# A change to a kernel

A Trainium2 kernel in raw Bass. Each change is traced through the code before it is run; then its result is given, and at the end why.

## The inputs

From the reference program:

~~~python
D_MODEL = 1024
BATCH = 1
SEQ = 512
DEPTH = 2
HEAD_DIM = 64
SB_HEADS = 8
SB_WIDTH = SB_HEADS * HEAD_DIM
SB_BLOCK = 128
LRU_WIDTH = 512
LRU_BLOCKS = 8
LRU_BLOCK_DIM = LRU_WIDTH // LRU_BLOCKS
LRU_C = 8.0
CONV_WIDTH = 4
AB_IN_WIDTH = 3 * SB_WIDTH + 2 * LRU_WIDTH
AB_MIX_WIDTH = SB_WIDTH + LRU_WIDTH
SWA_HEADS = 16
SWA_KV_HEADS = 4
SWA_GROUP = SWA_HEADS // SWA_KV_HEADS
SWA_WINDOW = 128
C_IN_WIDTH = (SWA_HEADS + 2 * SWA_KV_HEADS) * HEAD_DIM
C_MIX_WIDTH = SWA_HEADS * HEAD_DIM
ROPE_THETA = 10000.0
N_EXPERTS = 16
N_GROUPS = 4
GROUP_SIZE = N_EXPERTS // N_GROUPS
TOP_K = 2
D_FF = 512
PLE_DIM = 256
N_EVEN = (DEPTH + 1) // 2
N_ODD = DEPTH // 2
DEEPNORM_ALPHA = (2 * DEPTH) ** 0.25
DEEPNORM_BETA = (8 * DEPTH) ** -0.25
LN_EPS = 1e-5
kernel_name = "hybrid_sb_lru_swa_grouped_moe_deepnorm"
~~~

The reference program's inputs, by name, type and shape:

~~~text
x: float32 [1, 512, 1024]
p: float32 [2, 1, 512, 256]
positions: int32 [1, 512]
w_in_ab: float32 [1, 1024, 2560]
w_out_ab: float32 [1, 1024, 1024]
conv_w: float32 [1, 4, 512]
conv_b: float32 [1, 512]
lru_w_r: float32 [1, 8, 64, 64]
lru_b_r: float32 [1, 512]
lru_w_i: float32 [1, 8, 64, 64]
lru_b_i: float32 [1, 512]
lru_lambda: float32 [1, 512]
w_qkv_c: float32 [1, 1024, 1536]
w_out_c: float32 [1, 1024, 1024]
sinks_c: float32 [1, 16]
ln_mix_g: float32 [2, 1024]
ln_mix_b: float32 [2, 1024]
ln_ffn_g: float32 [2, 1024]
ln_ffn_b: float32 [2, 1024]
w_router: float32 [1024, 16]
b_router: float32 [16]
exp_w_gate: float32 [2, 16, 1024, 512]
exp_w_up: float32 [2, 16, 1024, 512]
exp_w_down: float32 [2, 16, 512, 1024]
ple_w_proj: float32 [2, 256, 1024]
ple_w_gate: float32 [2, 1024, 1024]
ple_b_gate: float32 [2, 1024]
~~~

## The kernel

This version passes the check below. Parts that the changes do not touch are left out, as marked.

~~~python
import concourse.bass as bass
from concourse import mybir
from contextlib import ExitStack
F32 = mybir.dt.float32
F32R = mybir.dt.float32r
BF16 = mybir.dt.bfloat16
I32 = mybir.dt.int32
ALU = mybir.AluOpType
ACT = mybir.ActivationFunctionType
AX = mybir.AxisListType
P = 128
D = 1024
S = 512
DEPTH = 2
NT = S // P
DC = D // P
# ... lines 17 to 19 left out
LRU = 512
LC = LRU // P
SWA_H, SWA_KV = 16, 4
GRP = SWA_H // SWA_KV
NE, NG, GS = 16, 4, 4
# ... lines 25 to 27 left out
ALPHA = (2 * DEPTH) ** 0.25
EPS = 1e-5
NEG = -1e30
SLOTS = 6
SLOT_W = DC * 512
# ... lines 33 to 46 left out
def trunk(nc, x, p, positions, w_in_ab, w_out_ab, conv_w, conv_b, lru_w_r, lru_b_r, lru_w_i,
# ... lines 48 to 50 left out
    with ExitStack() as ctx:
# ... lines 52 to 59 left out
        rounded = [nc.alloc_sbuf_tensor_at(f"rounded{k}", [P, DC, 512], F32R, offset=ring_at + k * SLOT_W * 4) for k in range(SLOTS)]
        x_high = nc.alloc_sbuf_tensor_at("x_high", [P, DC, S], F32R, offset=nc.sbuf_base - DC * S * 4)
        vec_mix = sb("vec_mix", [P, 2, D])
        w_bd = sb("w_bd", [P, 2, LC, P])
# ... lines 64 to 73 left out
        lru_p = sb("lru_p", [P, 8, LC])
        conv_p = sb("conv_p", [P, 4, LC])
        slots_bf = sb("slots_bf", [P, P], BF16)
        stri_bf = sb("stri_bf", [P, P], BF16)
        ones_bf = sb("ones_bf", [P, P], BF16)
        tok_id = sb("tok_id", [P, NT, 2], BF16)
# ... lines 80 to 91 left out
        bank = [ctx.enter_context(nc.psum_tensor(f"bank{i}", [P, 512], F32)) for i in range(8)]
        x_dram = [nc.dram_tensor(f"x_rows{i}", [S, D], F32).ap() for i in range(DEPTH)]
        y_dram = [[nc.dram_tensor(f"y_rows{i}_{w}", [NE * P, D], F32).ap() for w in range(WINDOWS)] for i in range(DEPTH)]
        def wk(at, n):
            return work[:, at:at + n]
# ... lines 97 to 100 left out
        def ple_raw(n):
            return slot(L_PLE[DEPTH - 1] + n).rearrange("p (c n) -> p c n", c=DC)
        def ring_times(n):
            return n // SLOTS + (n % SLOTS == 5)
        def proj_bank(n):
            return 2 + n % 4 if n < 16 else (5, 6, 7, 1)[n - 16]
        def slot(n):
            s = n % SLOTS
            return ring[:, s * SLOT_W:(s + 1) * SLOT_W]
        qT = wk(0, 2048).rearrange("p (c s) -> p c s", c=4)
        kT = wk(2048, 2048).rearrange("p (c s) -> p c s", c=4)
        v0 = wk(4096, 2048).rearrange("p (t n) -> p t n", t=NT)
        gr = wk(6144, 2048).rearrange("p (c s) -> p c s", c=LC)
        xr = wk(8192, 2048).rearrange("p (c s) -> p c s", c=LC)
        xc = wk(10240, 2048).rearrange("p (c s) -> p c s", c=LC)
        gi = wk(12288, 2048).rearrange("p (c s) -> p c s", c=LC)
        r_t = wk(14336, 512)
        r_d = wk(14848, 512)
        rows = work[0:36, 0:P]
        pos_row = work[32:36, P:2 * P].bitcast(I32)
        slot_i = wk(14336, P).bitcast(I32)
        turns_i = wk(14848, P).bitcast(I32).rearrange("p (t f) -> p t f", t=NT)
        zb = [wk(8192 + SEGW * i, SEGW) for i in range(3)]
        tb = [wk(12032 + SEGW * i, SEGW) for i in range(2)]
        raw = [wk(1280 * i, 1280) for i in range(2)]
        rope_a, rope_b = wk(2560, 1280), wk(3840, 1280)
        rot = [wk(5120 + 1536 * i, 1536) for i in range(2)]
        qT1 = wk(8192, 4096).rearrange("p (c s) -> p c s", c=8)
        kT1 = wk(12288, 2048).rearrange("p (c s) -> p c s", c=4)
        v1 = wk(14336, 1024).rearrange("p (t n) -> p t n", t=NT)
        sc = [wk(at, 1024).rearrange("p (h s) -> p h s", h=GRP) for at in (0, 1024, 6144)]
        pT1 = [wk(2048 + 1024 * i, 1024).rearrange("p (j n) -> p j n", j=2) for i in range(2)]
        y_sw = [wk(4096 + 1024 * i, 1024) for i in range(2)]
        vec_ffn = wk(0, 2048).rearrange("p (k n) -> p k n", k=2)
        b_ple = wk(2048, 1024)
        p_tok = wk(3072, 1024).rearrange("p (t n) -> p t n", t=NT)
        pT = wk(4096, 1024).rearrange("p (c s) -> p c s", c=2)
        xe = [wk(5120 + 1024 * i, 1024) for i in range(2)]
        xeT = [wk(7168 + 1024 * i, 1024).rearrange("p (c s) -> p c s", c=DC) for i in range(2)]
        hh = [wk(9216 + 512 * i, 512) for i in range(2)]
# ... lines 141 to 147 stand in the diff
        rsel = route[:, 0:64].rearrange("p (t e) -> p t e", t=NT)
        rwin = route[:, 64:96].bitcast(BF16).rearrange("p (t e) -> p t e", t=NT)
        wgt = route[:, 128:136].rearrange("p (k t) -> p k t", k=2)
        s_x = [sem(f"x_loaded{t}") for t in range(NT)]
        s_w0 = sem("first_weights_loaded")
        in_full = [sem(f"in_weights_loaded{k}") for k in range(5)]
        s_whi = sem("weights_high_ready")
        s_wlo = sem("weights_low_ready")
        s_xlo = sem("x_low_ready")
        s_small = sem("small_loaded")
        s_bd = sem("gates_loaded")
        s_vmix = sem("ln_mix_loaded")
        s_vffn = sem("ln_ffn_loaded")
        s_p = sem("p_loaded")
        s_posn = sem("positions_loaded")
        s_posf = sem("positions_cast")
        ring_full = [sem(f"ring_full{i}") for i in range(SLOTS)]
        s_ident = sem("ident_made")
        s_pool = sem("pool_step")
        s_const = sem("consts_made")
        s_dve = sem("dve_step")
        s_act = sem("act_step")
        tr_full = sem("transposed")
        tr_out = sem("transposed_copied")
        proj_full = sem("proj_summed")
        proj_out = sem("proj_copied")
        s_lrup = sem("lru_params_ready")
        s_conv = sem("conv_ready")
        gate_full = sem("lru_gates_summed")
        gate_out = sem("lru_gates_read")
        s_T = sem("lru_tanh_ready")
        s_u2 = sem("lru_u2_ready")
        s_sq = sem("lru_root_ready")
        s_lru = sem("lru_ready")
        z_full = sem("z_summed")
        z_out = sem("z_copied")
# ... lines 184 to 249 left out
        ov = {(i, w): [sem(f"ov_{n}_{i}_{w}") for n in ("enter", "loaded", "step", "written", "dve", "y_gathered", "x_gathered")]
              for i in range(DEPTH) for w in range(1, WINDOWS)}
# ... lines 252 to 272 left out
        def _(sp):
# ... lines 274 to 277 left out
            def last_use(n):
                for i in range(DEPTH):
# ... lines 280 to 338 left out
            for i in range(DEPTH):
# ... lines 340 to 352 left out
        def _(pe):
            mm, tr = nc.tensor.matmul, nc.tensor.transpose
# ... lines 355 to 382 left out
            def z_scores(h):
                r, c = HD * (h % 2), h // 2
                wait(pe, z_out, h)
                for kt in (0, 1, 3, 2):
                    o = SEG[kt]
                    b, o = bank[2 + o // 512], o % 512
                    last = mm(b[:, o:o + S - kt * P], kT[r:r + HD, c, kt * P:(kt + 1) * P], qT[r:r + HD, c, kt * P:S],
                              start=True, stop=True)
                last.then_inc(z_full, 1)
            for n in range(20):
                kind, j = n // 4, n % 4
                if n == 16:
                    pe.wait_ge(proj_out, 16)
                    pe.wait_ge(gate_out, 2 * LC)
# ... lines 397 to 399 left out
                pe.wait_ge(s_wlo, n + 1 if kind < 4 else 20)
# ... lines 401 to 403 left out
                hi, lo, cols = rounded[3 + kind % 2], rounded[kind % 3], slice(j * P, (j + 1) * P)
                xh, xl = x_high, rounded[5]
                for c in range(DC):
                    for k, (w, x_) in enumerate(((hi, xh), (hi, xl), (lo, xh))):
                        at_ = dict(start=c == 0 and k == 0, stop=c == DC - 1 and k == 2)
                        if kind < 4:
                            last = mm(o[:, :], w[:, c, cols], x_[:, c, :], **at_)
                        else:
                            last = mm(o[:, :], x_[:, c, cols], w[:, c, :], **at_)
                last.then_inc(proj_full, 1)
                if n in (7, 9, 11, 13):
                    c = (n - 7) // 2
                    if c == 0:
                        pe.wait_ge(s_bd, 16 * 7)
                        pe.wait_ge(s_const, 3)
                    pe.wait_ge(s_conv, c + 1)
                    for k in range(2):
                        wait(pe, gate_out, 2 * c - 1 + k)
                        mm(bank[6 + k][:, :], w_bd[:, k, c, :], xc[:, c, :], start=True, stop=True).then_inc(gate_full, 1)
            def after_sums(h):
# ... lines 424 to 426 left out
                for kt in (0, 1, 3, 2):
                    b, o = bank[5 + SEG[kt] // 512], SEG[kt] % 512
                    for k2 in range(kt, NT):
                        width = S - k2 * P
                        last = mm(b[:, o + (k2 - kt) * P:o + (k2 - kt) * P + width],
# ... lines 432 to 434 left out
            def weigh(h):
# ... lines 436 to 438 left out
                for kt in range(NT):
                    last = mm(bank[h % 2][:, kt * P:S], v0[:, kt, pair:pair + 2 * HD], zb[h % 3][:, SEG[kt]:SEG[kt] + S - kt * P],
                              start=kt == 0, stop=kt == NT - 1)
                last.then_inc(y_full, 1)
            def lru_part(K):
                t, n = divmod(K, 2)
                w = weights(L_OUT[0] + n)
                for c in range(LC):
                    mm(bank[2 + K][:, :], gr[:, c, t * P:(t + 1) * P], w[:, LC + c, :], start=c == 0, stop=False)
# ... lines 448 to 459 left out
                        lru_part(2)
                    weigh(h - 1)
            pe.wait_ge(y_out, SBH)
            def out_proj(i, t):
                for n in range(2):
                    K = 8 * i + 2 * t + n
                    w = weights(L_OUT[i] + n)
                    wait(pe, op_out, K - 3)
                    begun = i == 0 and K < 3
                    chunks = (list(range(DC)) if i == 1 else list(range(LC)) if begun else list(range(LC, DC)) + list(range(LC)))
                    for c in chunks:
                        src = gr[:, c - LC, :] if i == 0 and c >= LC else xT[:, c, :]
                        last = mm(bank[2 + K % 4][:, :], src[:, t * P:(t + 1) * P], w[:, c, :],
                                  start=c == chunks[0] and not begun, stop=c == chunks[-1])
                    last.then_inc(op_full, 1)
            def turn_normed(i, kind, t):
                pe.wait_ge(s_xln, 4 * (2 * i + kind) + t + 1)
                if i == DEPTH - 1 and kind == 1:
                    pe.wait_ge(s_xlo, 2 * NT + 2 * t)
                turn_x(t)
            def logits(i, t):
                for c in range(DC):
                    last = mm(bank[6][:, t * NE:(t + 1) * NE], xT[:, c, t * P:(t + 1) * P], w_rt[:, c, :],
                              start=c == 0, stop=c == DC - 1)
                if t == NT - 1:
                    last.then_inc(lg_full, 1)
            def out_and_turn(i):
                for t in range(NT + 2):
                    if t < NT:
                        out_proj(i, t)
                    if t >= 2:
                        xT_ready()
                        logits(i, t - 2)
                    if 1 <= t <= NT:
                        turn_normed(i, 0, t - 1)
            def table_sums(done, ready, value):
# ... lines 496 to 502 stand in the diff
                for b in range(2):
                    turn4(lambda k: p_tok[:, 2 * b + k % 2, (k // 2) * P:(k // 2 + 1) * P])
                pe.wait_ge(s_mask, i + 1)
                pe.wait_ge(tr_out, n_tr[0])
                for t in range(NT):
                    for t2 in range(t + 1):
                        mm(bank[7][:, t * NE:(t + 1) * NE], (stri_bf if t2 == t else ones_bf)[:, :], mask_bf[:, t2, :],
                           start=t2 == 0, stop=t2 == t)
                for t in range(NT):
                    last = mm(bank[7][:, NT * NE:(NT + 1) * NE], ones_bf[:, :], mask_bf[:, t, :], start=t == 0, stop=t == NT - 1)
                last.then_inc(rk_full, 1)
                table_sums(id_full, s_onehot, i + 1)
            def experts(i):
                N0 = NE * i
                L = L_MOE[i]
                def turn_xe(half, par, E):
                    b = bank[1 - half]
                    for k in range(4):
                        last = tr(b[:, k * P:(k + 1) * P], xe[par][:, 4 * half + k::DC], ident[:, :])
                    last.then_inc((xa_full, xb_full)[half], 1)
                def gate_up(par, E, n, j):
                    pe.wait_ge(xa_out, E + 1)
                    pe.wait_ge(xb_out, E + 1)
                    wait(pe, s_h, E - 1)
                    for k in range(2):
                        w = weights(n + k, j)
                        for c in range(DC):
                            last = mm(bank[2 + 2 * par + k][:, :], xeT[par][:, c, :], w[:, c, :], start=c == 0, stop=c == DC - 1)
                        last.then_inc((g_full, u_full)[k], 1)
                def turn_hidden(par, E):
                    pe.wait_ge(s_h, E + 1)
                    for k in range(FC):
                        last = tr(bank[0][:, k * P:(k + 1) * P], hh[par][:, k::FC], ident[:, :])
                    last.then_inc(ht_full, 1)
                def down(par, E, n, j, half):
                    if half == 0:
# ... lines 539 to 542 left out
                    for c in range(FC):
                        last = mm(bank[6 + half][:, :], hT[par][:, c * P:(c + 1) * P], w[:, c, half * 512:(half + 1) * 512],
# ... lines 545 to 575 left out
            def window(i, w):
# ... lines 577 to 579 left out
                with pe.Fori(0, NE) as e:
# ... lines 581 to 589 left out
                    for k in range(2):
                        for c in range(DC):
                            last = mm(bank[2 + k][:, :], xeT[0][:, c, :], slot(own + k)[:, c * 512:(c + 1) * 512], start=c == 0, stop=c == DC - 1)
# ... lines 593 to 598 left out
                    for k in range(2):
                        for c in range(FC):
                            last = mm(bank[6 + k][:, :], hT[0][:, c * P:(c + 1) * P], slot(own + 2)[:, c * D + k * 512:c * D + (k + 1) * 512],
# ... lines 602 to 604 left out
            def ple_and_turn(i):
                def gate(t, n):
# ... lines 607 to 610 left out
                    if i == DEPTH - 1:
                        pe.wait_ge(s_wlo, 20 + n + 1)
                        pe.wait_ge(s_xlo, 2 * NT + 2 * t + 2)
                        products = ((x_high, rounded[n]), (x_high, rounded[3 + n]), (rounded[2], rounded[n]))
                    else:
                        products = ((xT, w),)
                    for c in range(DC):
                        for k, (x_, w_) in enumerate(products):
                            last = mm(bank[2 + K % 4][:, :], x_[:, c, ts], w_[:, c, :], start=c == 0 and k == 0,
# ... lines 620 to 624 left out
                def embed(t, n):
# ... lines 626 to 628 left out
                    for c in range(2):
                        last = mm(bank[6 + n][:, :], pT[:, c, t * P:(t + 1) * P], w[:, c, n * 512:(n + 1) * 512],
# ... lines 631 to 637 left out
                for t in range(NT + 1):
# ... lines 639 to 646 left out
                    if i + 1 < DEPTH and t >= 1:
                        pe.wait_ge(s_px, 8 * i + 2 * t)
                        turn_x(t - 1)
            def qkv():
                xT_ready()
                for t in range(NT + 1):
                    if t < NT:
                        for n in range(3):
# ... lines 655 to 657 left out
                            for c in range(DC):
                                last = mm(bank[2 + K % 6][:, :], xT[:, c, t * P:(t + 1) * P], w[:, c, :], start=c == 0, stop=c == DC - 1)
# ... lines 660 to 664 left out
            def scores(u):
# ... lines 666 to 668 left out
                for g in (0, 2, 1, 3):
# ... lines 670 to 672 left out
                    last = mm(o, qT1[r:r + HD, h // 2, b * P:(b + 1) * P], kT1[r:r + HD, kv, lo:(b + 1) * P], start=True, stop=True)
                last.then_inc(sc_full, 1)
            def swa():
# ... lines 676 to 685 left out
                def weigh_v(u):
# ... lines 687 to 692 left out
                    for g in range(GRP):
                        for j in js:
                            last = mm(bank[6 + u % 2][:, g * HD:(g + 1) * HD], pT1[u % 2][:, j, g * P:(g + 1) * P],
# ... lines 696 to 715 left out
            for i in range(DEPTH):
# ... lines 717 to 728 left out
        def _(act):
# ... lines 730 to 744 left out
            for k, v in enumerate((conv_b, lru_b_r, lru_b_i, lru_lambda)):
                act.dma_start(rows[LC * k:LC * k + LC, :], v[0].rearrange("(c p) -> c p", p=P)).then_inc(s_small, 16)
# ... lines 747 to 749 left out
            act.wait_ge(s_const, 1)
            for k, w in enumerate((lru_w_r, lru_w_i)):
                for h in range(2):
                    act.dma_start(w_bd[h * HD:(h + 1) * HD, k, :, h * HD:(h + 1) * HD],
# ... lines 754 to 764 left out
            def high(n):
# ... lines 766 to 773 left out
                A(rounded[3 + k % 2][:, :, b], w_raw(k)[:, :, b], ACT.Copy).then_inc(s_whi, 1)
# ... lines 775 to 792 left out
            for n in range(20):
# ... lines 794 to 798 left out
                if n == 16:
                    act.wait_ge(s_u2, LC)
# ... lines 801 to 809 left out
                if n in (8, 10, 12, 14):
# ... lines 811 to 813 left out
                    act.wait_ge(gate_full, 2 * c + 1)
                    wait(act, s_u2, c)
                    A(r_t, bank[6][:, :], ACT.Tanh, scale=0.5, bias=lru_p[:, 1, c:c + 1]).then_inc(gate_out, 1)
                    act.wait_ge(gate_full, 2 * c + 2)
# ... lines 818 to 831 left out
            def moe_loads(i):
# ... lines 833 to 837 left out
                if i + 1 < DEPTH:
# ... lines 839 to 916 left out
            def ple(i):
# ... lines 918 to 920 left out
                def after(t):
                    if i + 1 < DEPTH:
# ... lines 923 to 927 left out
                if i == DEPTH - 1:
                    to = x_high
                    for n in range(2):
                        act.wait_ge(ring_full[(L_PLE[i] + n) % SLOTS], 16 * ring_times(L_PLE[i] + n))
                        A(rounded[n][:, :, :], ple_raw(n), ACT.Copy).then_inc(s_whi, 1)
# ... lines 933 to 982 left out
            for i in range(DEPTH):
# ... lines 984 to 994 left out
        def _(dve):
# ... lines 996 to 1003 left out
            def x_low(g):
# ... lines 1005 to 1007 left out
                V.tensor_tensor(rounded[5][at_], bank[(g + 1) % 2][:, :].rearrange("p (c s) -> p c s", c=4), x_high[at_].bitcast(F32),
                                ALU.subtract).then_inc(s_xlo, 1)
            def low(n):
                k, b = n // 4, slice(n % 4 * P, (n % 4 + 1) * P)
                dve.wait_ge(s_whi, n + 1)
                V.tensor_tensor(rounded[k % 3][:, :, b], w_raw(k)[:, :, b], rounded[3 + k % 2][:, :, b].bitcast(F32), ALU.subtract).then_inc(s_wlo, 1)
# ... lines 1014 to 1021 left out
            dve.wait_ge(s_const, 2)
            pos_f, frq = route[:, 0:4], band[:, 0:32]
            ang = route[:, 64:192].rearrange("p (t f) -> p t f", t=NT)
            link(V.tensor_tensor(ang, pos_f.unsqueeze(2).to_broadcast([P, NT, 32]),
                                 frq.unsqueeze(1).to_broadcast([P, NT, 32]), ALU.mult))
# ... lines 1027 to 1056 left out
            def decay(c):
# ... lines 1058 to 1063 left out
                V.scalar_tensor_tensor(gi[:, c, :], r_t, 2.0, r_t, ALU.subtract, ALU.mult).then_inc(s_u2, 1)
            for n in range(16):
                for m in split_at(n):
                    low(m)
                if 1 <= n < 1 + LC:
# ... lines 1069 to 1073 left out
            for c in range(LC):
# ... lines 1075 to 1089 left out
                last.then_inc(s_arg, 1)
            def y_copy(h):
                dve.wait_ge(y_full, h + 1)
                r = HD * (h % 2)
                V.tensor_copy(xT[r:r + HD, h // 2, :], bank[h % 2][r:r + HD, :]).then_inc(y_out, 1)
            softplus(0)
            for h in range(SBH + 1):
                if h + 1 < SBH:
                    softplus(h + 1)
                if h < SBH:
                    argument(h)
                if h >= 1:
                    y_copy(h - 1)
            def ln_stats(i, kind, t):
                for k in range(2):
                    last = V.bn_stats(st[:, t, k, :], x_tok[:, t, k * 512:(k + 1) * 512])
                link(last)
                link(V.bn_aggr(mv[:, t, :], st[:, t, :, :]))
                V.tensor_scalar(lnp[:, t, 0:1], mv[:, t, 1:2], EPS, None, ALU.add).then_inc(s_ve, 1)
            def ln_scale(i, kind, t, g, b):
                K = 4 * (2 * i + kind) + t + 1
                V.scalar_tensor_tensor(x_tok[:, t, :], x_tok[:, t, :], mv[:, t, 0:1], g, ALU.subtract, ALU.mult).then_inc(s_xc, 1)
                dve.wait_ge(s_xc, K)
                dve.wait_ge(s_rstd, K)
                V.scalar_tensor_tensor(x_tok[:, t, :], x_tok[:, t, :], lnp[:, t, 1:2], b, ALU.mult, ALU.add).then_inc(s_xln, 1)
            def add_and_norm(i):
                dve.wait_ge(s_vmix, 32 * (i + 1))
                for t in range(NT):
                    for n in range(2):
                        K = 8 * i + 2 * t + n
                        dve.wait_ge(op_full, K + 1)
                        xs = x_tok[:, t, n * 512:(n + 1) * 512]
                        last = V.scalar_tensor_tensor(xs, xs, ALPHA, bank[2 + K % 4][:, :], ALU.mult, ALU.add).then_inc(op_out, 1)
                    dve.wait_ge(op_out, 8 * i + 2 * t + 2)
                    ln_stats(i, 0, t)
                    ln_scale(i, 0, t, vec_mix[:, 0, :], vec_mix[:, 1, :])
# ... lines 1126 to 1133 stand in the diff
                link(V.tensor_copy(route[:, 192:224], bank[4][:, 0:2 * NE]))
                two = route[:, 192:224].rearrange("p (e k) -> p e k", k=2)
                return V.tensor_tensor(idx_i[:, :], two[:, :, 0], two[:, :, 1], ALU.add)
            def router(i):
                off = [14336 + 64]
                def tmp(n):
                    off[0] += n
                    return work[:, off[0] - n:off[0]]
                pr = r_probs
                te = pr.rearrange("p (t e) -> p t e", t=NT)
                gx = pr.rearrange("p (g x) -> p g x", x=GS)
                t1, c1, oh1, oh2, pr2, rk = (tmp(64) for _ in range(6))
                v3 = lambda a: a.rearrange("p (g x) -> p g x", x=GS)
                t3 = lambda a: a.rearrange("p (t e) -> p t e", t=NT)
                g1, g2, mk, gsum, geq, ohg, m1, m2 = (tmp(16) for _ in range(8))
                gm, p1, p2, den = (tmp(4) for _ in range(4))
                over = lambda a, n: a.unsqueeze(2).to_broadcast([P, a.shape[1], n])
                key = key4[:, :].unsqueeze(1).to_broadcast([P, NT * NG, GS])
                key_g = key4[:, :].unsqueeze(1).to_broadcast([P, NT, NG])
                def first_max(src3, mx, oh3, t3_, c3, mk_, n, key_):
                    link(V.tensor_reduce(mx, src3, AX.X, ALU.max))
                    link(V.tensor_tensor(t3_, src3, over(mx, n), ALU.is_equal))
                    link(V.tensor_tensor(c3, t3_, key_, ALU.mult))
                    link(V.tensor_reduce(mk_, c3, AX.X, ALU.max))
                    link(V.tensor_tensor(oh3, c3, over(mk_, n), ALU.is_equal))
                dve.wait_ge(lg_full, i + 1)
                link(V.tensor_tensor(te, bank[6][:, 0:NT * NE].rearrange("p (t e) -> p t e", t=NT),
                                     b_rt[:, :].unsqueeze(1).to_broadcast([P, NT, NE]), ALU.add))
                link(V.tensor_reduce(gm, te, AX.X, ALU.max))
                V.tensor_tensor(te, te, over(gm, NE), ALU.subtract).then_inc(s_lg, 1)
                dve.wait_ge(s_ex, i + 1)
                link(V.tensor_reduce(den, te, AX.X, ALU.add))
                link(V.reciprocal(den, den))
                link(V.tensor_tensor(te, te, over(den, NE), ALU.mult))
                first_max(gx, g1, v3(oh1), v3(t1), v3(c1), mk, GS, key)
                link(V.scalar_tensor_tensor(pr2, oh1, -4.0, pr, ALU.mult, ALU.add))
                first_max(v3(pr2), g2, v3(oh2), v3(t1), v3(c1), mk, GS, key)
                link(V.tensor_tensor(gsum, g1, g2, ALU.add))
                first_max(v3(gsum), gm, v3(ohg), v3(geq), v3(m1), p1, NG, key_g)
                V.tensor_tensor(v3(oh1), v3(oh1), over(ohg, GS), ALU.mult)
                V.tensor_tensor(m1, g1, ohg, ALU.mult)
                link(V.tensor_tensor(v3(oh2), v3(oh2), over(ohg, GS), ALU.mult))
                V.tensor_tensor(m2, g2, ohg, ALU.mult)
                V.tensor_tensor(mask_bf[:, :, :], t3(oh1), t3(oh2), ALU.add).then_inc(s_mask, 1)
                link(V.tensor_tensor(c1, oh1, oh2, ALU.add))
                dve.wait_ge(rk_full, i + 1)
                link(V.scalar_tensor_tensor(rsel, t3(bank[7][:, 0:64]), 1.0, t3(c1), ALU.add, ALU.mult))
                link(V.tensor_scalar(rsel, rsel, 1.0, None, ALU.subtract))
                one_hots(0).then_inc(s_onehot, 1)
                dve.wait_ge(id_full, i + 1)
                table().then_inc(s_idx, 1)
                link(V.tensor_copy(rk, bank[7][:, 0:64]))
                link(V.tensor_reduce(p1, v3(m1), AX.X, ALU.add))
                link(V.tensor_reduce(p2, v3(m2), AX.X, ALU.add))
                link(V.tensor_tensor(den, p1, p2, ALU.add))
                link(V.reciprocal(den, den))
                V.tensor_tensor(wgt[:, 0, :], p1, den, ALU.mult)
                link(V.tensor_tensor(wgt[:, 1, :], p2, den, ALU.mult))
                link(V.tensor_reduce(m1[:, 0:1], bank[7][:, 64:80], AX.X, ALU.max))
                V.tensor_copy(most_i[:, :], m1[:, 0:1]).then_inc(s_most, 1)
                link(V.tensor_tensor(t3(t1), t3(rk), e_base[:, :].unsqueeze(1).to_broadcast([P, NT, NE]), ALU.add))
                for w in range(1, WINDOWS):
                    link(V.tensor_scalar(pr2, rk, float(w * P), float((NE - 1) * P), ALU.is_ge, ALU.mult))
                    link(V.tensor_tensor(t1, t1, pr2, ALU.add))
                for k, oh in enumerate((oh1, oh2)):
                    link(V.tensor_tensor(pr2, t1, oh, ALU.mult))
                    link(V.tensor_reduce(p1, t3(pr2), AX.X, ALU.add))
                    link(V.tensor_copy(pos_i[:, 0, k, :], p1))
                    for w in range(1, WINDOWS):
                        link(V.tensor_scalar(p1, p1, float(-NE * P), None, ALU.add))
                        link(V.tensor_scalar(p2, p1, 0.0, float(8 * NE * P), ALU.is_lt, ALU.mult))
                        link(V.tensor_tensor(pos_i[:, w, k, :], p1, p2, ALU.add))
            def experts(i):
                N0 = NE * i
                def hT_copy(par, E):
                    dve.wait_ge(ht_full, E + 1)
                    V.tensor_copy(hT[par], bank[0][:, :]).then_inc(ht_out, 1)
                def hidden(par, E):
                    dve.wait_ge(s_th, E + 1)
                    V.scalar_tensor_tensor(th[par], th[par], 1.0, bank[2 + 2 * par][:, :], ALU.add, ALU.mult).then_inc(s_hg, 1)
                    dve.wait_ge(s_hg, E + 1)
                    dve.wait_ge(u_full, E + 1)
                    V.scalar_tensor_tensor(hh[par], th[par], 0.5, bank[3 + 2 * par][:, :], ALU.mult, ALU.mult).then_inc(s_h, 1)
                hidden(0, N0)
                with dve.Fori(0, NE // 2 - 1) as j:
                    hT_copy(0, 2 * j + N0)
                    hidden(1, 2 * j + (N0 + 1))
# ... lines 1221 to 1233 left out
                one_hots(w, link_1).then_inc(step, 1)
                dve.wait_ge(step, 2)
                table(link_2).then_inc(step, 1)
                with dve.Fori(0, NE) as e:
                    def before(name):
                        dve.wait_ge(step, e * OV + (at[name] - 1))
                    before("silu")
                    V.scalar_tensor_tensor(th[0], th[0], 1.0, bank[2][:, :], ALU.add, ALU.mult).then_inc(step, 1)
                    before("h")
                    V.scalar_tensor_tensor(hh[0], th[0], 0.5, bank[3][:, :], ALU.mult, ALU.mult).then_inc(step, 1)
                    before("hT_out")
                    V.tensor_copy(hT[0], bank[0][:, :]).then_inc(step, 1)
                dve.wait_ge(step, OV * NE + OV_ROUTE)
            def combine_and_ple(i):
                dve.wait_ge(s_vffn, 48 * (i + 1))
                def combine(t):
                    y = yg[t % 2]
                    dve.wait_ge(s_xa, NT * i + t + 1)
                    dve.wait_ge(s_yg[t % 2], 32 * (2 * i + t // 2 + 1))
                    link(V.scalar_tensor_tensor(x_tok[:, t, :], y[:, 0, :], wgt[:, 0, t:t + 1], x_tok[:, t, :], ALU.mult, ALU.add))
                    V.scalar_tensor_tensor(x_tok[:, t, :], y[:, 1, :], wgt[:, 1, t:t + 1], x_tok[:, t, :], ALU.mult, ALU.add).then_inc(s_comb, 1)
                    dve.wait_ge(s_comb, NT * i + t + 1)
                    ln_stats(i, 1, t)
                    ln_scale(i, 1, t, vec_ffn[:, 0, :], vec_ffn[:, 1, :])
                def biased(t, n):
                    K = 8 * i + 2 * t + n
                    dve.wait_ge(pg_full, K + 1)
                    wait(dve, s_px, K - 1)
                    V.tensor_tensor(gt[n], bank[2 + K % 4][:, :], b_ple[:, n * 512:(n + 1) * 512], ALU.add).then_inc(s_pg, 1)
                def gated(t, n):
                    K = 8 * i + 2 * t + n
                    dve.wait_ge(s_pt, K + 1)
                    V.scalar_tensor_tensor(gt[n], gt[n], 1.0, bank[6 + n][:, :], ALU.add, ALU.mult).then_inc(s_pp, 1)
                    dve.wait_ge(s_pp, K + 1)
                    xs = x_tok[:, t, n * 512:(n + 1) * 512]
                    return V.scalar_tensor_tensor(xs, gt[n], 0.5, xs, ALU.mult, ALU.add).then_inc(s_px, 1)
# ... lines 1270 to 1275 stand in the diff
                        for a in range(2):
                            g = TR_PLE + 2 * t + a
                            at_ = (slice(None), slice(4 * a, 4 * a + 4), slice(t * P, (t + 1) * P))
# ... lines 1279 to 1289 stand in the diff
                    biased(t, 1)
                    gated(t, 0)
                    gated(t, 1)
                    if t + 2 < NT:
                        combine(t + 2)
                        tile_low(t + 2)
            def qkv():
                dve.wait_ge(s_rope, 3)
                for t in range(NT):
                    r = raw[t % 2]
                    dve.wait_ge(qkv_out, 3 * t + 3)
                    if t >= 2:
                        dve.wait_ge(tr_full, TR_QKV + 3 * (t - 1))
                    link(V.tensor_tensor(rope_a.rearrange("p (h f) -> p h f", f=32), r.rearrange("p (h f) -> p h f", f=32),
                                         cos_t[:, t, :].unsqueeze(1).to_broadcast([P, 40, 32]), ALU.mult))
                    dve.wait_ge(s_ropeb, t + 1)
                    V.tensor_tensor(rot[t % 2][:, 0:1024], rope_a[:, 0:1024], rope_b[:, 0:1024], ALU.add)
                    kd = rot[t % 2][:, 1024:1536].rearrange("p (k two d) -> p k two d", k=SWA_KV, two=2)
                    for c in range(2):
                        last = V.tensor_tensor(kd[:, :, c, :], rope_a[:, 1024:1280].rearrange("p (k d) -> p k d", d=HD),
                                               rope_b[:, 1024:1280].rearrange("p (k d) -> p k d", d=HD), ALU.add)
                    last.then_inc(s_rot, 1)
                    dve.wait_ge(s_rot, t + 1)
            def swa():
                def softmax_in(u):
                    b, kv = divmod(u, SWA_KV)
                    lo = 0 if b else P
                    s_, m = sc[u % 3], sm[:, u % 4, :]
                    dve.wait_ge(sc_full, u + 1)
                    wait(dve, pt_full, u - 2)
                    for k in range(2):
                        src = bank[2 + 2 * (u % 2) + k][:, :].rearrange("p (h s) -> p h s", h=2)
                        last = V.scalar_tensor_tensor(s_[:, k::2, lo:], src[:, :, lo:], HD ** -0.5,
                                                      band[:, lo:].unsqueeze(1).to_broadcast([P, 2, 2 * P - lo]), ALU.mult, ALU.add)
                    last.then_inc(sc_out, 1)
                    dve.wait_ge(sc_out, u + 1)
# ... lines 1326 to 1328 left out
                    V.tensor_tensor(m[:, 12:16], sinks[:, GRP * kv:GRP * (kv + 1)], m[:, 0:4], ALU.subtract).then_inc(s_nm, 1)
                def normed(u):
# ... lines 1331 to 1338 left out
                    V.tensor_tensor(y_sw[b % 2][:, kv * 256:(kv + 1) * 256].rearrange("p (h d) -> p h d", h=GRP),
                                         bank[6 + u % 2][:, 0:256].rearrange("p (h d) -> p h d", h=GRP),
                                         m[:, 16:20].unsqueeze(2).to_broadcast([P, GRP, HD]), ALU.mult).then_inc(pv_out, 1)
# ... lines 1342 to 1348 left out
            for i in range(DEPTH):
# ... lines 1350 to 1356 left out
                combine_and_ple(i)
        @block.gpsimd
        def _(pool):
            G = nc.gpsimd
            n_seq = [0]
            def link(inst):
                inst.then_inc(s_pool, 1)
                n_seq[0] += 1
                pool.wait_ge(s_pool, n_seq[0])
            def select(ap, op, fill, base, pattern, mult):
                return G.affine_select(out=ap, in_=ap, pattern=pattern, compare_op=op, fill=fill, base=base, channel_multiplier=mult)
            link(G.memset(ident[:, :], 0.0))
            select(ident[:, :], ALU.not_equal, 1.0, 0, [[-1, P]], 1).then_inc(s_ident, 1)
            G.memset(w_bd[:, :, :, :], 0.0).then_inc(s_const, 1)
            for f in range(32):
                last = G.memset(band[:, f:f + 1], 10000.0 ** (-f / 32))
            last.then_inc(s_const, 1)
            G.memset(neg_tri[:, :], -1.0)
            G.memset(neg_ones[:, :], -1.0)
            G.memset(stri_bf[:, :], 1.0)
            G.memset(ones_bf[:, :], 1.0)
            G.memset(mhalf[:, :], -0.5)
            for k in range(4):
                G.memset(key4[:, k:k + 1], float(4 - k))
            link(G.iota(slot_i, pattern=[[1, P]], base=0, channel_multiplier=0))
            link(G.tensor_copy(slots_bf[:, :], slot_i))
            link(G.iota(slot_i[:, 0:NE], pattern=[[P, NE]], base=0, channel_multiplier=0))
            link(G.tensor_copy(e_base[:, :], slot_i[:, 0:NE]))
            link(G.iota(slot_i[:, 0:NT], pattern=[[0, NT]], base=0, channel_multiplier=1))
            link(G.tensor_copy(tok_id[:, :, 0], slot_i[:, 0:NT]))
            link(G.iota(slot_i[:, 0:NT], pattern=[[P, NT]], base=0, channel_multiplier=0))
            link(G.tensor_copy(tok_id[:, :, 1], slot_i[:, 0:NT]))
            select(neg_tri[:, :], ALU.is_ge, 0.0, 0, [[-1, P]], 1)
            select(stri_bf[:, :], ALU.is_gt, 0.0, 0, [[1, P]], -1).then_inc(s_const, 1)
            pool.wait_ge(s_rope, 2)
            link(G.memset(band[:, :], 0.0))
            link(select(band[:, :], ALU.is_ge, NEG, P, [[-1, 2 * P]], 1))
            link(select(band[:, :], ALU.is_gt, NEG, 0, [[1, 2 * P]], -1))
            G.tensor_scalar(sin_t[:, 0, :, :], sin_t[:, 1, :, :], -1.0, None, ALU.mult).then_inc(s_rope, 1)
            def mask(t, done):
                for kt in range(NT):
                    last = select(t[:, SEG[kt]:SEG[kt] + P], ALU.is_gt, 0.0, 0, [[1, P]], -1)
                last.then_inc(done, 1)
            def softplus_mask(h):
                pool.wait_ge(s_sp, h + 1)
                mask(tb[h % 2], s_spm)
            softplus_mask(0)
            for h in range(SBH):
                if h + 1 < SBH:
                    softplus_mask(h + 1)
                pool.wait_ge(s_w, h + 1)
                mask(zb[h % 3], s_wm)
            def inverse_root(i, kind, t):
                K = 4 * (2 * i + kind) + t + 1
                pool.wait_ge(s_ve, K)
                G.tensor_tensor(lnp[:, t, 1:2], lnp[:, t, 0:1], mhalf[:, :], ALU.pow).then_inc(s_rstd, 1)
            def gather(dst, rows, index, done, **bound):
                G.indirect_dma_start(dst, None, rows, bass.IndirectOffsetOnAxis(ap=index, axis=0), **bound).then_inc(done, 16)
            def experts(i):
                N0 = NE * i
                pool.wait_ge(s_idx, i + 1)
                pool.wait_ge(s_xd, 64 * (i + 1))
                for e in range(NE):
                    if e >= 2:
                        pool.wait_ge(xb_full, N0 + e - 1)
                    gather(xe[e % 2], x_dram[i], idx_i[:, e:e + 1], xe_full[e % 2])
            def window(i, w):
                _, loaded, step = ov[i, w][:3]
                for e in range(NE):
                    pool.wait_ge(step, OV * e + OV_ROUTE)
                    gather(xe[0], x_dram[i], idx_i[:, e:e + 1], ov[i, w][6])
                pool.wait_ge(step, OV * NE + OV_ROUTE)
                pool.wait_ge(ov[i, w][3], 16 * NE)
            def combine(i, most):
                for s in y_wr:
                    pool.wait_ge(s, 16 * (NE // 2) * (i + 1))
                def rows(t):
                    wait(pool, s_comb, NT * i + t - 1 if t >= 2 else 0)
                    for w in range(1, WINDOWS):
                        with pool.If(most > w * P):
                            for k in range(2):
                                gather(yg[t % 2][:, k, :], y_dram[i][w], pos_i[:, w, k, t:t + 1], ov[i, w][5],
                                       bounds_check=NE * P - 1, oob_is_err=False)
                            pool.wait_ge(ov[i, w][5], 32 * (t + 1))
                    for k in range(2):
                        gather(yg[t % 2][:, k, :], y_dram[i][0], pos_i[:, 0, k, t:t + 1], s_yg[t % 2],
# ... lines 1443 to 1448 stand in the diff
                        rows(t + 2)
            def rope():
                for t in range(NT):
                    r = raw[t % 2].rearrange("p (h two f) -> p h two f", two=2, f=32)
                    o = rope_b.rearrange("p (h two f) -> p h two f", two=2, f=32)
                    pool.wait_ge(qkv_out, 3 * t + 3)
                    wait(pool, s_rot, t)
                    for k in range(2):
                        last = G.tensor_tensor(o[:, :, k, :], r[:, :, 1 - k, :],
                                               sin_t[:, k, t, :].unsqueeze(1).to_broadcast([P, 20, 32]), ALU.mult)
                    last.then_inc(s_ropeb, 1)
            for i in range(DEPTH):
                if i == 1:
                    rope()
                for t in range(NT):
                    inverse_root(i, 0, t)
                experts(i)
                combine(i, overflow(pool, i, window))
_INS = ["x", "p", "positions", "w_in_ab", "w_out_ab", "conv_w", "conv_b", "lru_w_r", "lru_b_r", "lru_w_i",
        "lru_b_i", "lru_lambda", "w_qkv_c", "w_out_c", "sinks_c", "ln_mix_g", "ln_mix_b", "ln_ffn_g",
        "ln_ffn_b", "w_router", "b_router", "exp_w_gate", "exp_w_up", "exp_w_down", "ple_w_proj",
        "ple_w_gate", "ple_b_gate"]
def kernel(**inputs):
    import numpy as _np
    import concourse.bacc as _bacc
    from concourse import mybir as _mybir
    from concourse.bass_utils import run_bass_kernel_spmd as _run
    nc = _bacc.Bacc("TRN2", target_bir_lowering=False, num_devices=1)
    arrays, args = {}, []
    for name in _INS:
        a = _np.ascontiguousarray(inputs[name])
        arrays[f"in_{name}_dram"] = a
        args.append(nc.dram_tensor(f"in_{name}_dram", a.shape, _mybir.dt.from_np(a.dtype), kind="ExternalInput").ap())
    args.append(nc.dram_tensor("out_0_dram", (1, S, D), _mybir.dt.float32, kind="ExternalOutput").ap())
    trunk(nc, *args)
    r = _run(nc, [arrays], core_ids=[0])
    return r.results[0]["out_0_dram"]
~~~

## The check

Each version is built for the chip and then run in the instruction-level simulator with its race detector on. The run must end, and the outputs must be finite and agree with the reference within bounds. A version can fail by a data race, a semaphore race, a deadlock, NaN or inf, wrong values, a read of memory that it has not written, or a refusal by the build. The simulator fills memory that was never written with NaN and refuses most reads of bytes that still belong to an earlier tile.

## Change 1, to the kernel above

~~~diff
--- before.py
+++ after.py
@@ -141,7 +141,8 @@
         hT = [wk(10240 + 512 * i, 512) for i in range(2)]
         th = [wk(11264 + 512 * i, 512) for i in range(2)]
         yy = [wk(12288 + 1024 * i, 1024) for i in range(2)]
-        onehot = [wk(10240 + 1024 * t, 1024).bitcast(BF16).rearrange("p (e s) -> p e s", e=NE) for t in range(NT)]
+        onehot = [wk(10240 + 1024 * t, 1024).bitcast(BF16).rearrange("p (s e) -> p s e", e=NE) for t in range(NT)]
+        places = w_bd[:, :, :, :].rearrange("p k c o -> p (k c o)").bitcast(BF16).rearrange("p (s e) -> p s e", e=NE)
         yg = [wk(5120 + 2048 * i, 2048).rearrange("p (k n) -> p k n", k=2) for i in range(2)]
         gt = [wk(9216 + 512 * i, 512) for i in range(2)]
         r_probs = wk(14336, 64)
@@ -496,7 +497,7 @@
                 pe.wait_ge(ready, value)
                 for e in range(NE):
                     for t in range(NT):
-                        last = mm(bank[4][:, 2 * e:2 * e + 2], onehot[t][:, e, :], tok_id[:, t, :], start=t == 0, stop=t == NT - 1)
+                        last = mm(bank[4][:, 2 * e:2 * e + 2], onehot[t][:, :, e], tok_id[:, t, :], start=t == 0, stop=t == NT - 1)
                 last.then_inc(done, 1)
             def router(i):
                 pe.wait_ge(s_p, 16 * (i + 1))
@@ -1126,8 +1127,7 @@
             def one_hots(w, link=link):
                 link(V.tensor_scalar(rwin[:, :, :], rsel[:, :, :], float(-w * P), None, ALU.add))
                 for t in range(NT):
-                    last = V.tensor_tensor(onehot[t], rwin[:, t, :].unsqueeze(2).to_broadcast([P, NE, P]),
-                                           slots_bf[:, :].unsqueeze(1).to_broadcast([P, NE, P]), ALU.is_equal)
+                    last = V.tensor_tensor(onehot[t], places, rwin[:, t, :].unsqueeze(1).to_broadcast([P, P, NE]), ALU.is_equal)
                 return last
             def table(link=link):
                 sums = bank[4][:, 0:2 * NE].rearrange("p (e k) -> p e k", k=2)
@@ -1270,6 +1270,7 @@
                 def weights_low(n):
                     if i == DEPTH - 1:
                         dve.wait_ge(s_whi, 20 + n + 1)
+                        dve.wait_ge(s_wlo, 20 + n)
                         V.tensor_tensor(rounded[3 + n][:, :, :], ple_raw(n), rounded[n][:, :, :].bitcast(F32), ALU.subtract).then_inc(s_wlo, 1)
                 def tile_low(t):
                     if i == DEPTH - 1:
@@ -1279,11 +1280,10 @@
                             dve.wait_ge(tr_out, g + 1)
                             V.tensor_tensor(rounded[2][at_], bank[g % 2][:, :].rearrange("p (c s) -> p c s", c=4),
                                             x_high[at_].bitcast(F32), ALU.subtract).then_inc(s_xlo, 1)
-                weights_low(0)
                 combine(0)
                 tile_low(0)
+                combine(1)
                 weights_low(1)
-                combine(1)
                 tile_low(1)
                 for t in range(NT):
                     biased(t, 0)
@@ -1443,6 +1443,9 @@
                                bounds_check=NE * P - 1, oob_is_err=False)
                 rows(0)
                 rows(1)
+                if i == DEPTH - 1:
+                    pool.wait_ge(s_whi, 20 + 1)
+                    G.tensor_tensor(rounded[3][:, :, :], ple_raw(0), rounded[0][:, :, :].bitcast(F32), ALU.subtract).then_inc(s_wlo, 1)
                 for t in range(NT):
                     inverse_root(i, 1, t)
                     if t + 2 < NT:
~~~

### Trace

1. Hunks in order.
 - Hunk 1: `onehot[t]` is viewed as `p (s e) -> p s e`. A new name `places` views all of `w_bd` as BF16, [P, s, e].
 - Hunk 2: the stationary operand in `table_sums` becomes `onehot[t][:, :, e]`. It touches bank 4.
 - Hunk 3: `one_hots` compares `places` with `rwin` broadcast over s, where it had compared `slots_bf` broadcast over e.
 - Hunk 4: `weights_low(n)` adds `dve.wait_ge(s_wlo, 20 + n)`.
 - Hunk 5: `weights_low(0)` is removed, and `weights_low(1)` moves after `combine(1)`.
 - Hunk 6: the Pool engine, in the last layer, waits for `s_whi` 21, writes `rounded[3]` and increments `s_wlo`.

2. Shapes. `w_bd` is [P, 2, LC, P], which is 2*4*128 = 1024 fp32 words or 2048 BF16 elements per partition. With e = 16, s is 128. `onehot[t]` is 1024 words, likewise [P, 128, 16]. `rwin[:, t, :].unsqueeze(1).to_broadcast([P, P, NE])` is [P, 128, 16]. All three operands agree. `onehot[t][:, :, e]` has 128 columns at a step of 16 BF16 elements, with element offsets 0+e, 16+e, ..., 2032+e. The old slice had the same 128 columns contiguous. The output is still partition s, columns 2e and 2e+1 of bank 4. The layout change is consistent between writer and reader.

3. Does the strided stationary operand break a rule? Its partitions come from dim 0, and the later dim is an element step along the partition, as the Trainium skill's SBUF page requires. The addresses are multiples of 2 bytes. The accumulation flags in bank 4 are unchanged. This closes.

4. Pool handover, semaphore values. By the last PLE, `s_wlo` stands at 20 from the `low(n)` calls. Pool adds 1 to reach 21. DVE then waits for 20 + 1 = 21 before its own subtract for n = 1, which takes it to 22. PE's `gate` waits for `20 + n + 1`, so 21 for n = 0 and 22 for n = 1. Can DVE's increment satisfy PE's wait for 21 in Pool's place? No: the added DVE wait holds it until 21 exists. The order is fixed, so no semaphore race appears here.

5. Pool handover, memory. `rounded[3]` lies on ring slot 3. Could expert weights still be read from it? At the start of `combine`, Pool waits for `y_wr` at `16 * (NE // 2) * (i + 1)` on each semaphore. Those output writes follow the down products of all experts, and a window's end is covered by `pool.wait_ge(ov[i, w][3], 16 * NE)`. `ple_raw(0)` and `rounded[0]` are covered by `s_whi` 21: ACT increments it after `act.wait_ge(ring_full...)` and its copy. GpSimd reads two SBUF fp32 inputs and writes SBUF, so PSUM is untouched. `.bitcast(F32)` matches the form DVE used.

6. Could Pool wait for ever? Its wait for `s_whi` 21 stands before `inverse_root(i, 1, 0)`. DVE's `combine(0)` needs that root through `s_rstd`, so DVE blocks until Pool passes. ACT's printed line waits only for `ring_full` before `A(rounded[n]...)`. Lines 918 to 920, ahead of it, are left out. `rows(0)` and `rows(1)` precede Pool's wait and need no new DVE work, since `wait(pool, s_comb, ...)` is 0 for t < 2. After the subtract, Pool serves roots 0 and 1, so DVE leaves `combine(1)` and finds `s_wlo` at 21. No cycle is visible.

7. Who writes slot numbers under `places`? The comparison needs `places[p, s, e] = s` for every p and e. The diff adds no instruction whose output is `places`. The hunk offsets are +1, +1, 0, +1 and 0, and each follows from the previous hunk's net line count, so no further net change in lines is missing between them. The printed writers of the bytes are `G.memset(w_bd[:, :, :, :], 0.0)` and ACT's DMAs of `lru_w_r` and `lru_w_i` into `w_bd[h * HD:(h + 1) * HD, k, :, h * HD:(h + 1) * HD]`. `slots_bf` is still filled by `G.tensor_copy(slots_bf[:, :], slot_i)`, but `one_hots` no longer reads it. At the first router, `places` therefore holds the two 16-bit halves of the LRU gate weights, plus zeros in the off-diagonal blocks.

8. First trip, w = 0, t = 0, partition 0. `rwin` is the token's rank in each chosen expert and -1 elsewhere. The words with o = 0..63 are weights, and those with o = 64..127 are zero. BF16 index 128..255 of the first 128-word row is zero, so s = 8..15 is zero for all 16 e. A token of rank 0 for an expert yields 1 at s = 8..15, then at s = 24..31, and so on. It should yield 1 only at s = 0. A middle case: a token of rank 5 should match at s = 5, but the cells hold weight halves or 0.0, so it matches none, barring a chance bit pattern. The last slot, s = 127, holds zero for partitions 0..63, so a rank-0 token there matches it instead of one of rank 127.

9. Consequence. `table_sums` yields the rank-0 token's id in about half the slots and 0 in most others. `idx_i` then makes `xe` gather the wrong rows. `combine` still fetches by `pos_i`, computed from the true ranks, so a token of rank 5 receives the expert output of some other row. Nearly all tokens get a wrong MoE contribution in both layers.

10. Might another failure come earlier? The bytes of `places` are written, so no unwritten read occurs. The weight DMAs are ordered before DVE through PE's `s_bd` wait, `gate_full` and ACT's chain to the attention work. Index sums are single token ids apart from rare chance matches, so they stay mostly below 512. Low halves of fp32 weights can be NaN patterns as BF16, but an equality test gives 0 or 1 from them, so the NaN would stop at the input.

11. Weighing. The Pool handover, the semaphore order and the strided operand hold on the printed lines. The missing fill of `places` is certain on every schedule and corrupts the slot table from the first router on. The forecast is finite, wrong output. A finiteness check on the comparison's inputs is the lesser possibility.

Verdict before the run: it gives wrong values (chance of passing: 3 in 100).

### Result

The version produced NaN or inf.

~~~text
NonfiniteError: w_bd has 262 nan elements, 0.099945068359375%
~~~

## Trying a fix

Step 7 found the missing fill; step 10 misjudged its symptom. The 262 nan elements are 0.0999% of 128 × 2048 = 262144, the BF16 elements of `w_bd` read through `places`. The new `one_hots` operand sets it off. Slot numbers must be written after the gate products.

~~~diff
--- before.py
+++ after.py
@@ -1157,4 +1157,8 @@
                     link(V.tensor_reduce(mk_, c3, AX.X, ALU.max))
                     link(V.tensor_tensor(oh3, c3, over(mk_, n), ALU.is_equal))
+                if i == 0:
+                    dve.wait_ge(s_const, 3)
+                    dve.wait_ge(gate_full, 2 * LC)
+                    V.tensor_copy(places, slots_bf[:, :].unsqueeze(2).to_broadcast([P, P, NE]))
                 dve.wait_ge(lg_full, i + 1)
                 link(V.tensor_tensor(te, bank[6][:, 0:NT * NE].rearrange("p (t e) -> p t e", t=NT),
~~~

The copy overwrites all 2048 BF16 elements with s, exact up to 127. `gate_full` at 8 puts it after PE's last read of `w_bd`, and `s_const` at 3 after the fill of `slots_bf`. Linked DVE steps follow before `one_hots`, and no semaphore count changes. A later use of `w_bd` in a left-out line, or a fault in the Pool subtraction hidden until now, remains the risk; both look unlikely. Chance of passing: 86 in 100.

The patched version passed the check.

The run confirms the missing fill and clears the subtraction on Pool that the forecast named as a risk; the patched version was not run on a chip. The patch cures the fault, because `places` now holds slot numbers before `one_hots`. It keeps the whole change and adds only two DVE waits and one DVE copy in the first router. The waits on `s_const` and `gate_full` were not tested apart. No other printed place needs mending.

## Why change 1 failed

An operand must hold, when it is read, the values that the computation needs under that view; that rule comes from the code, and the stop on NaN from the message. Before the change the comparison read `slots_bf`, which Pool had filled. A chip would be harmed: zeros and weight halves are not slot numbers, so expert rows are gathered wrongly (not run).

The trace in hindsight. Steps 7 to 9 reached the missing fill; step 10 chose the wrong symptom. It says "Low halves of fp32 weights can be NaN patterns as BF16, but an equality test gives 0 or 1 from them, so the NaN would stop at the input." That assumed that only results are checked for finiteness. The stated check lists "NaN or inf" as a failure apart from wrong values and does not limit it to the outputs.

A count was available before the run: half of each partition's 1024 words are weights, which makes 65536 low halves across 128 partitions. If their bits were uniform, about 65536 / 256 * 127 / 128 = 254 would be NaN, so some were nearly certain. The comparison also comes before the matmuls of `table_sums` and before any gathered row or output, so NaN is met ahead of wrong values. Step 11 repeated the error by calling the finiteness check "the lesser possibility". The wrong table that steps 8 and 9 describe is real, but it comes later. The trace named no second fault, and the patched version showed none.

To carry over. When a change puts a new operand or view in place of an old one, find the instruction that writes the values the new one must hold. If the view reads fp32 bytes as BF16, also count how many low halves can be NaN patterns. If some can, rank NaN at that read ahead of the wrong values that would follow from it.
